# A change to a kernel

A Trainium2 kernel in raw Bass. Each change is traced through the code before it is run; then its result is given, and at the end why.

## The inputs

From the reference program:

~~~python
D_MODEL = 1024
BATCH = 1
SEQ = 256
DEPTH = 1
PLE_DIM = 256
DIFF_HEADS = 4
DIFF_HEAD_DIM = 64
DIFF_WIDTH = DIFF_HEADS * 2 * DIFF_HEAD_DIM
MOBA_HEADS = 8
MOBA_HEAD_DIM = 64
MOBA_WIDTH = MOBA_HEADS * MOBA_HEAD_DIM
MOBA_BLOCK = 256
MOBA_TOPK = 3
ROT_DIM = 16
ROPE_THETA = 500000.0
Q_CHUNK = 128
N_BRANCHES = 2
IN_COLS = 4 * DIFF_WIDTH + 4 * MOBA_WIDTH + N_BRANCHES * D_MODEL
EPS = 1e-6
SUBLN_EPS = 1e-5
D_MIX = D_MODEL
HEAD_DIM = 64
NSA_HEADS = 8
NSA_KV_HEADS = 2
NSA_WIDTH = NSA_HEADS * HEAD_DIM
KV_W = NSA_KV_HEADS * HEAD_DIM
CONV_GROUPS = 8
CONV_WIDTH = D_MIX - NSA_WIDTH
CONV_K = 3
CMP_BLK = 32
CMP_STRIDE = 16
SEL_BLK = 64
SEL_TOPN = 8
WINDOW = 512
Q_BLK = 64
FORCE_SCORE = 1e4
REL_BUCKETS = 32
REL_MAX_DIST = 128
PEER_HEADS = 8
PEER_NKEYS = 128
PEER_EXPERTS = PEER_NKEYS * PEER_NKEYS
PEER_QDIM = 128
PEER_TOPK = 16
PEER_CHUNK = 128
IN_COLS_2 = sum(IN_SIZES)
SPLIT_POINTS = tuple(int(v) for v in np.cumsum(IN_SIZES)[:-1])
def setup_inputs(seed=0):
    out = dict(first_inputs(seed))
    for name, value in second_inputs(seed + 1).items():
        if name != "x":
            out[name + "_2"] = value
    return out
def setup_inputs(seed=0):
    import zlib
    import numpy as np
    out = dict(_drawn_inputs(seed))
    spreads = {}
    factors = {'norm_g': 4.678,
     'lambda_k1': 6.171,
     'lambda_q2': 6.301,
     'lambda_k2': 2.765,
     'subln_g': 8.0,
     'ln_ffn_g_2': 4.019,
     'cmp_pe_k_2': 8.0,
     'cmp_pe_v_2': 3.416,
     'norm_attn_g_2': 4.507,
     'norm_conv_g_2': 4.831}
    for name, (base, spread) in spreads.items():
        noise = np.random.default_rng([zlib.crc32(name.encode()), seed]).standard_normal(out[name].shape)
        drawn = base * np.exp(spread * noise) if base else spread * noise
        out[name] = __import__('jax').numpy.asarray(drawn.astype(out[name].dtype))
    for name, factor in factors.items():
        out[name] = (out[name] * factor).astype(out[name].dtype)
    return out
~~~

## The kernel

This version passes the check below. Parts that the changes do not touch are left out, as marked.

~~~python
from contextlib import ExitStack
import numpy as np
import concourse.bass as bass
from concourse import mybir
F32 = mybir.dt.float32
F32R = mybir.dt.float32r
BF16 = mybir.dt.bfloat16
U32 = mybir.dt.uint32
ALU = mybir.AluOpType
ACT = mybir.ActivationFunctionType
AX = mybir.AxisListType.X
P = 128
T = 256
TT = T // P
D = 1024
KC = D // P
DH = 64
HEADS = 8
HALF = HEADS // 2
NKEYS = 128
TOPK = 16
NEG = -1e30
LOWEST = -3.0e38
LAM_INIT = 0.8 - 0.6 * float(np.exp(-0.3 * 0))
EPS, SUBLN_EPS = 1e-6, 1e-5
SCALE = DH ** -0.5
UBANKS = (0, 1, 6, 7)
SOFT_TILE, SEL_TILE = 40, 44
TILE_STEPS = 12
SOFT_STEP = 2 * TILE_STEPS + 2
TOPK_STEPS = SOFT_STEP + 3
CMP_N, CMP_PAD = (T - 32) // 16 + 1, 32
RING = 4
HSLOT = D // 2
# ... lines 35 to 89 left out
STEPS, SLOTS = plan()
NSLOT = len(SLOTS)
SLOT_AT = {}
for _n, (_s, _i) in enumerate(SLOTS):
    SLOT_AT.setdefault(_s, _n)
SPLIT = {_n: _k for _k, _n in enumerate(n for n, (s, _) in enumerate(SLOTS) if s[0] not in ("ple", "cmpk", "cmpv"))}
NSPLIT = len(SPLIT)
SLOT_OF_SPLIT = {_k: _n for _n, _k in SPLIT.items()}
POOL_TILES = 48
QUADS = T // 4
# ... lines 100 to 105 stand in the diff
                  ("attn_g", 4), ("conv_g", 4), ("subln_g", 1), ("conv_w", 12), ("b_mod", 48),
                  ("lam", 256), ("rel", 8)):
    PAR[_name] = (_at, _at + _w)
    _at += _w
# ... lines 110 to 112 left out
for _name, _w in (("ident", P), ("perm", P), ("cos", T), ("sin", T), ("mask", TRI), ("iota", P),
# ... lines 114 to 117 left out
def block_program(nc, x_t, p_t, params, consts, weights, c_rows, mods, w2k, w2v, pe, keys, u_t, v_rows, final_rows,
                  bias_dram, g_dram, out_t):
    with ExitStack() as ctx:
        def sb(name, shape, dt=F32):
            return ctx.enter_context(nc.sbuf_tensor(name, shape, dt))
        def sem(name):
            return ctx.enter_context(nc.semaphore(name))
        psum = ctx.enter_context(nc.psum_tensor("psum", [P, 8, 512], F32))
        arena = sb("arena", [P, P, T])
        ring = sb("ring", [P, RING, D])
        xres = sb("xres", [P, KC, T])
# ... lines 129 to 132 left out
        s_sb = sb("s_sb", [P, TT * 2 * HEADS * NKEYS])
        par = sb("par", [P, NPAR])
        ident = sb("ident", [P, P])
        iota = sb("iota", [P, P])
        ones = sb("ones", [P, P])
# ... lines 138 to 140 left out
        std = sb("std", [P, T])
        rstd = sb("rstd", [P, T])
# ... lines 143 to 155 left out
        def flat(a, n):
            return arena[:, a:a + n, :].rearrange("p a b -> p (a b)")
        QK, RAW, DV, MV, SIL, SIG, OT = 0, 16, 32, 36, 40, 48, 64
# ... lines 159 to 163 left out
        XT, GROW, LROW, DIAG, YG = 0, 8, 12, 16, 20
# ... lines 165 to 172 left out
        sel = flat(100, 3).rearrange("p (i k j) -> p i k j", i=TT, k=3)
# ... lines 174 to 190 left out
        def ex_of(p):
            return flat(EX + 3 * (p % 2), 3).rearrange("p (m c) -> p m c", m=2)
        def pt_of(p):
            return flat(PT + 3 * (p % 3), 3).rearrange("p (m c) -> p m c", m=2)
        bias_rows = flat(SC, 12).rearrange("p (h j) -> p h j", h=HEADS)
        def scores_of(i):
            n = 2 * HEADS * NKEYS
            return s_sb[:, n * i:n * i + n].rearrange("p (m h k) -> p m h k", m=2, h=HEADS)
# ... lines 199 to 212 stand in the diff
        diag = flat(DIAG, 4).rearrange("p (c k) -> p c k", c=KC)
        y_gated = flat(YG, 8).rearrange("p (i d) -> p i d", i=TT)
        def y_bank(i, b):
            return psum[:, 2 + 2 * i + b, :]
        def half_of(b):
            return slice(b * HSLOT, b * HSLOT + HSLOT)
# ... lines 219 to 232 left out
        slot_in = [sem(f"slot_in{i}") for i in range(RING)]
# ... lines 234 to 247 left out
        lo0_done = sem("lo0_done")
        lo1_done = sem("lo1_done")
        lo2_done = sem("lo2_done")
        half_used = sem("half_used")
# ... lines 252 to 291 left out
        topk_step = sem("topk_step")
        picked = sem("picked")
        soft_exp = sem("soft_exp")
        act_done = sem("act_done")
# ... lines 296 to 305 stand in the diff
        g_in = sem("g_in")
        weighted = sem("weighted")
        act_hi = sem("act_hi")
        act_lo = sem("act_lo")
        y_done = sem("y_done")
        xt_done = sem("xt_done")
        xt_read = sem("xt_read")
        diag_done = sem("diag_done")
        gate_row_done = sem("gate_row_done")
        gate_row_read = sem("gate_row_read")
# ... lines 316 to 355 left out
        AT = {s: n for n, s in enumerate(a_order)}
# ... lines 357 to 403 left out
        NHALF = n_half
# ... lines 405 to 426 left out
        def _(sp):
            def load_slot(n):
                if n >= RING:
                    if n - RING in SPLIT:
                        k = SPLIT[n - RING]
                        sp.wait_ge(lo0_done, k + 1)
                        sp.wait_ge(lo1_done, k + 1)
                    else:
                        who, value = freer(n - RING)
                        sp.wait_ge(who, value)
                sp.dma_start(ring[:, n % RING, :], weights[n]).then_inc(slot_in[n % RING], 16)
            sp.dma_start(xres[:, :, :], x_t).then_inc(x_in, 16)
            sp.dma_start(par[:, :], params).then_inc(x_in, 16)
            load_slot(0)
            load_slot(1)
            for name, dst in (("ident", ident[:, :]), ("iota", iota[:, :]), ("valid", valid[:, :]),
                              ("cos", cos_t), ("sin", sin_t), ("mask", mask), ("perm", perm)):
                sp.dma_start(dst, consts[:, CST[name][0]:CST[name][1]]).then_inc(small_in, 16)
            sp.dma_start(rel_c[0:33, :], consts[0:33, CST["rev"][0]:CST["fwd"][1]]).then_inc(small_in, 16)
            sp.dma_start(blk(PTOK, 2), p_t).then_inc(small_in, 16)
            sp.dma_start(c_act, c_rows).then_inc(small_in, 16)
# ... lines 448 to 450 left out
            for n in range(RING, NSLOT):
                if n == first2:
                    sp.wait_ge(x_ready, KC)
                    sp.dma_start(w2s[:, 0, :], w2k).then_inc(cmp_in, 16)
                    sp.dma_start(w2s[:, 1, :], w2v).then_inc(cmp_in, 16)
                    for w in range(2):
                        sp.dma_start(win_of(w)[:, 2, :], pe[w]).then_inc(cmp_in, 16)
                load_slot(n)
            def load_tile(src, base, s, n, waits):
                for who, value in waits:
                    sp.wait_ge(who, value)
                sp.dma_start(ring[:, (base + s) % RING, :], src[n]).then_inc(slot_in[(base + s) % RING], 16)
# ... lines 463 to 470 left out
            with sp.Fori(spill_from // RING, (spill_from + QUADS) // RING) as it:
                for s in range(RING):
                    n = it * RING + s
                    load_tile(u_t, NSLOT, s, n, ((lo1_done, NSPLIT + n - RING + 1),))
                    if s % 2:
                        sp.wait_ge(g_read, n - spill_from + 1)
                        at = (it * 2 + s // 2 - spill_from // 2) * (8 * GRP)
                        sp.dma_start(g_dram[:, :, bass.ds(at, 8 * GRP)],
                                     stage[:, s // 2].rearrange("p r t g -> p r (t g)")).then_inc(spilled[s // 2], 16)
            def reload(j):
                sp.dma_start(s_sb[:, :], g_dram[:, j, :]).then_inc(g_in, 16)
            for n in range(spill_from + QUADS, P):
                load_tile(u_t, NSLOT, n % RING, n, ((lo1_done, NSPLIT + n - RING + 1),))
                if n == spill_from + QUADS:
                    for i in range(2):
                        sp.wait_ge(spilled[i], 16 * (QUADS // 4))
                    sp.wait_ge(route_done, QUADS)
                    reload(0)
            def load_v_group(j, more):
# ... lines 490 to 508 stand in the diff
                sp.dma_start(out_t[k // 2][:, half_of(k % 2)], x_rows[:, k // 2, half_of(k % 2)]).then_inc(stored, 16)
            sp.wait_ge(stored, 16 * 4)
        @block.tensor
        def _(pe_):
# ... lines 513 to 524 left out
            def mm(out, lhs, rhs, start, stop, **kw):
                return nc.tensor.matmul(out, lhs, rhs, start=start, stop=stop, **kw)
# ... lines 527 to 575 left out
            for s in STEPS:
# ... lines 577 to 626 left out
                elif kind == "proj":
                    base = 0 if s[1] in FIRST1 + FILL1 else 8
# ... lines 629 to 639 left out
                elif kind == "scores":
# ... lines 641 to 643 left out
                    if p < 8:
                        pe_.wait_ge(rope_done, 16)
                        pe_.wait_ge(v_read, VT[("proj", "mv", 3)] + 1)
                        base = QK if p < 4 else QK + 8
# ... lines 648 to 781 left out
                elif kind == "route":
                    pe_.wait_ge(peer_in, 16)
                    pe_.wait_ge(v_read, NVB)
                    for x in range(4):
                        i, first = x // 2, 4 * (x % 2)
                        if x >= 2:
                            pe_.wait_ge(key_read, x - 1)
                        for m in range(2):
                            for j in range(4):
                                hd = first + j
                                pe_.wait_ge(a_read, filled("wq", hd))
                                last = mm(psum[:, 2 + 2 * (x % 2) + m, j * P:j * P + P],
# ... lines 794 to 800 stand in the diff
                out = psum[:, UBANKS[s % 4], 0:T]
                for b in range(2):
# ... lines 803 to 812 stand in the diff
                    last.then_inc(act_done if b else half_used, 1)
# ... lines 814 to 848 stand in the diff
                k = NSPLIT + P + s
                pe_.wait_ge(act_hi, n + 1)
                pe_.wait_ge(act_lo, n + 1)
                for b in range(2):
                    pe_.wait_ge(hi_done, 2 * (NSPLIT + P + n) + b + 1)
# ... lines 854 to 860 stand in the diff
                        mm(out, h_hi[:, s % 4, t], w1, first, False)
                        mm(out, h_lo[:, s % 4, t], w1, False, False)
                        last = mm(out, h_hi[:, s % 4, t], w0, False, final)
                    last.then_inc(y_done if b else half_used, 1)
            def turn_residual():
                pe_.wait_ge(act_read, P)
                for k in range(4):
                    for c in range(4):
                        nb, t = 4 * (k % 2) + c, slice(P * (k // 2), P * (k // 2) + P)
                        last = nc.tensor.transpose(psum[:, UBANKS[k], c * P:c * P + P], xres[:, nb, t], ident[:, :])
                    last.then_inc(xt_done, 1)
            def spread_gate():
                pe_.wait_ge(diag_done, 1)
                pe_.wait_ge(xt_read, 4)
                for b in range(2):
                    mm(psum[:, UBANKS[b], :], ones[:, :], diag[:, 4 * b:4 * b + 4, :].rearrange("p c k -> p (c k)"), True, True)\
                        .then_inc(gate_row_done, 1)
            for s in range(4):
                v_tile(s, s, s == 0, False)
            with pe_.Fori(1, 6) as it:
                for s in range(4):
                    v_tile(s, it * 4 + s, False, False)
            turn_residual()
# ... lines 884 to 892 left out
        def _(act):
            def empty(n, dst, func=ACT.Copy, cols=None, **kw):
                act.wait_ge(a_done, n + 1)
                src = abuf(n) if cols is None else abuf(n)[:, 0:cols]
                nc.scalar.activation(dst, src, func, **kw).then_inc(a_read, 1)
            def square(src, dst, done):
                nc.scalar.activation(dst, src, ACT.Square).then_inc(done, 1)
# ... lines 900 to 909 left out
            def high(half, src):
                nc.scalar.activation(w_hi[:, half, :], src, ACT.Copy).then_inc(hi_done, 1)
# ... lines 912 to 918 left out
            def high_u(s, n, first):
                for b in range(2):
                    act.wait_ge(slot_in[(NSLOT + s) % RING], slot_count(NSLOT + s, n - s))
                    if first:
                        act.wait_ge(*half_free[NSPLIT - 2 + s, b])
                    elif b:
                        act.wait_ge(act_done, n - 1)
                    else:
                        act.wait_ge(half_used, NHALF + n - 1)
                    at = b * HSLOT
                    high((2 * (NSPLIT + s) + b) % 4, ring[:, (NSLOT + s) % RING, at:at + HSLOT])
            def high_parts(kind, chunks):
                for c in chunks:
                    src, made, free = part_of(kind, c)
                    act.wait_ge(*made)
                    act.wait_ge(*free)
                    nc.scalar.activation(h_hi[:, c, :], src, ACT.Copy).then_inc(part_hi, 1)
# ... lines 936 to 951 left out
            for s in STEPS:
# ... lines 953 to 974 left out
                elif kind == "norm":
# ... lines 976 to 990 left out
                    if k != 1:
                        first = {0: 0, 2: 8, 3: 16}[k]
# ... lines 993 to 1011 left out
                elif kind == "proj" and s[1] in ("kc", "vc"):
                    act.wait_ge(a_done, AT[s] + 1)
                    win = win_of(0 if s[1] == "kc" else 1)
                    for g in range(2):
                        src = abuf(AT[s])[DH * g:DH * g + DH, :]
# ... lines 1017 to 1079 left out
                elif kind in ("cmpk1", "cmpv1"):
# ... lines 1081 to 1083 left out
                    else:
                        n = AT[s + (1,)]
                        act.wait_ge(a_done, n + 1)
                        for r in range(4):
                            rows = slice(32 * r, 32 * r + 32)
# ... lines 1089 to 1091 left out
                elif kind == "cmps":
                    act.wait_ge(cmp_vec, 4)
                    nc.scalar.activation(flat(CSC, 2), flat(CSC, 2), ACT.Exp).then_inc(cmp_exp, 1)
# ... lines 1095 to 1106 left out
                elif kind == "route":
                    for n in range(2):
                        high_u(n, n, True)
                    for x in range(4):
                        i, first = x // 2, 4 * (x % 2)
# ... lines 1112 to 1116 left out
            def gelu(s, n):
                act.wait_ge(act_done, n + 1)
                nc.scalar.activation(arena[:, n, :], psum[:, UBANKS[s % 4], 0:T], ACT.Gelu_apprx_tanh)\
                    .then_inc(act_read, 1)
# ... lines 1121 to 1131 left out
            act.wait_ge(topk_step, SOFT_STEP)
            nc.scalar.activation(blk(106), blk(106), ACT.Exp).then_inc(soft_exp, 1)
            u_loop(SOFT_TILE, POOL_TILES + COPY_LAG)
            act.wait_ge(sel_done, 1)
            def copy_quad(s, q, more):
                if s % 2 == 0 and more is not None:
# ... lines 1138 to 1145 stand in the diff
                gelu(s + 2, first + s - 2)
                copy_quad(s, s, None)
            with act.Fori(first // 4 + 1, (first + QUADS) // 4) as it:
                for s in range(4):
                    high_u(s, it * 4 + s, False)
                    gelu(s + 2, it * 4 + s - 2)
                    copy_quad(s, it * 4 + s - first, it - first // 4)
# ... lines 1153 to 1155 left out
            def high_v(s, n, first):
                for b in range(2):
                    act.wait_ge(slot_in[(NSLOT + P + s) % RING], slot_count(NSLOT + P + s, n - s))
                    if first:
                        act.wait_ge(*((half_used, NHALF + P + n - 1), (act_done, P + n - 1))[b])
                    elif b:
                        act.wait_ge(y_done, n - 1)
                    else:
                        act.wait_ge(half_used, NHALF + P + n - 1)
# ... lines 1165 to 1188 stand in the diff
                    act.wait_ge(y_done, 24)
                    nc.scalar.activation(x_rows[:, k // 2, half_of(k % 2)], psum[:, UBANKS[k], :], ACT.Copy).then_inc(xt_read, 1)
                if n in (40, 41):
                    b = n - 40
                    act.wait_ge(gate_row_done, b + 1)
                    nc.scalar.activation(gate_row[:, half_of(b)], psum[:, UBANKS[b], :], ACT.Copy).then_inc(gate_row_read, 1)
            act_tiles(48, P)
            nc.scalar.activation(small[:, 60:62], eps_c[:, :], ACT.Sqrt)
            for k in range(4):
                act.wait_ge(x3_ready, k + 1)
                nc.scalar.activation(y_gated[:, k // 2, half_of(k % 2)], x_rows[:, k // 2, half_of(k % 2)], ACT.Square,
                                     accum_out=small[:, 16 + k:17 + k]).then_inc(row_squared, 1)
            act.wait_ge(row_ssq, 1)
            nc.scalar.activation(small[:, 22:24], small[:, 20:22], ACT.Sqrt, scale=1.0 / D, bias=eps_c[:, 0:1])\
                .then_inc(row_std, 1)
        @block.gpsimd
        def _(pool):
            def low(k, half, src, hi_value, done):
                pool.wait_ge(hi_done, hi_value)
                nc.gpsimd.tensor_tensor(w_lo[:, half, :], src, w_hi[:, half, :].bitcast(F32), ALU.subtract)\
                    .then_inc(done, 1)
            def load_mod(m):
                if m >= 2:
                    pool.wait_ge(mod_done, m - 1)
                pool.dma_start(flat(MODR[24 <= m < 40] + 4 * (m % 2), 4), mods[m]).then_inc(mod_in[m % 2], 16)
            k_lo = 0
            for s in STEPS:
                kind = s[0]
                while k_lo <= ahead(s):
                    src = ring[:, SLOT_OF_SPLIT[k_lo] % RING, HSLOT:D]
                    low(k_lo, (2 * k_lo + 1) % 4, src, 2 * k_lo + 2, lo1_done)
                    k_lo += 1
                if kind in WIDE:
                    for j in range(KC):
                        while k_lo <= ahead_in(s, j):
                            src = ring[:, SLOT_OF_SPLIT[k_lo] % RING, HSLOT:D]
# ... lines 1225 to 1252 left out
                elif kind == "proj" and s[1] in rope_blocks:
# ... lines 1254 to 1256 left out
                    nc.gpsimd.tensor_tensor(blk(QK + b), blk(RAW + b), cos_t, ALU.mult).then_inc(cos_done, 1)
# ... lines 1258 to 1273 left out
                elif kind == "conv":
                    for b in s[1:]:
                        pool.wait_ge(a_read, filled("proj", f"ch{b}"))
                        nc.gpsimd.tensor_tensor(blk(CONV + 4 + b), blk(CONV + 4 + b), blk(CONV + 8 + b), ALU.mult)\
                            .then_inc(z_done, 1)
                    for b in s[1:]:
                        pool.wait_ge(conv_step, 3 * b + 3)
                        nc.gpsimd.tensor_tensor(blk(OT + b), blk(PROD + b), blk(CONV + b), ALU.mult)\
                            .then_inc(conv_done, 1)
                elif s == ("mix", 0):
# ... lines 1284 to 1312 stand in the diff
            def bc(ap, shape):
                return ap.to_broadcast(shape)
            def inverse(std_value, ready):
                dve.wait_ge(a_read, std_value)
                v.reciprocal(rstd[:, :], std[:, :]).then_inc(rstd_ready, 1)
                dve.wait_ge(rstd_ready, ready)
            def low(half, src, hi_value):
                dve.wait_ge(hi_done, hi_value)
                v.tensor_tensor(w_lo[:, half, :], src, w_hi[:, half, :].bitcast(F32), ALU.subtract)\
                    .then_inc(lo0_done, 1)
            def modulation(m):
# ... lines 1324 to 1327 left out
                v.tensor_tensor_reduce(junk, flat(MODR[24 <= m < 40] + 4 * (m % 2), 4), c_act, 1.0, pcol("b_mod", m),
                                       ALU.mult, ALU.add, mod[:, m:m + 1]).then_inc(mod_done, 1)
            def rope(b):
# ... lines 1331 to 1333 left out
                v.tensor_tensor(tmp, vbuf(n), sin_t, ALU.mult).then_inc(v_read, 1)
# ... lines 1335 to 1337 left out
            v.memset(ones[:, :], 1.0).then_inc(const_set, 1)
# ... lines 1339 to 1351 left out
            for s in STEPS:
# ... lines 1353 to 1359 left out
                if kind == "small":
# ... lines 1361 to 1366 left out
                    v.tensor_tensor(small[:, 4:5], small[:, 3:4], small[:, 2:3], ALU.subtract).then_inc(lam_step, 1)
# ... lines 1368 to 1374 left out
                    for i in range(TT):
                        src = psum[:, 7, 8 * (1 - i) * HEADS:(8 * (1 - i) + CMP_N) * HEADS]
# ... lines 1377 to 1386 left out
                elif kind == "norm":
# ... lines 1388 to 1417 left out
                    first = {0: 0, 2: 8, 3: 16}[k]
# ... lines 1419 to 1437 left out
                elif kind == "proj" and s[1] in ("dv", "mv"):
                    rows = flat(DV if s[1] == "dv" else MV, 4).rearrange("p (i n) -> p i n", i=TT)
# ... lines 1440 to 1539 left out
                elif kind == "cmps":
# ... lines 1541 to 1544 left out
                    for g in range(2):
                        src = psum[:, 6 + g, 0:T].rearrange("p (i c) -> p i c", i=TT)
# ... lines 1547 to 1619 left out
            for i in range(TT):
# ... lines 1621 to 1650 left out
                for k in range(2):
                    dve.wait_ge(picked, 4 * i + k + 1)
                    v.tensor_tensor(cmp_of(k), cmp_of(k), bc(top_f[:, k, :, :].unsqueeze(2), [P, HEADS, TOPK, TOPK]),
                                    ALU.mult).then_inc(picked, 1)
                for k in range(2):
                    dve.wait_ge(picked, 4 * i + k + 3)
# ... lines 1657 to 1663 stand in the diff
            dve.wait_ge(topk_step, at + 1)
            v.tensor_tensor(best, best, bc(gsum[:, 0, :].unsqueeze(2), [P, TT * HEADS, TOPK]), ALU.subtract)\
                .then_inc(topk_step, 1)
            dve.wait_ge(soft_exp, 1)
            v.tensor_reduce(gsum[:, 1, :], best, AX, ALU.add).then_inc(topk_step, 1)
            dve.wait_ge(topk_step, at + 3)
            v.reciprocal(gsum[:, 2, :], gsum[:, 1, :]).then_inc(topk_step, 1)
            dve.wait_ge(topk_step, at + 4)
            for i in range(TT):
                last = v.tensor_tensor(sel[:, i, 2, :].rearrange("p (h k) -> p h k", h=HEADS), best_v[:, i, :, :],
# ... lines 1674 to 1717 stand in the diff
                half = (2 * (NSPLIT + P + s) + 1) % 4
                v.tensor_tensor(w_lo[:, half, :], ring[:, (NSLOT + P + s) % RING, HSLOT:D], w_hi[:, half, :].bitcast(F32),
                                ALU.subtract).then_inc(lo1_done, 1)
# ... lines 1721 to 1743 stand in the diff
            dve.wait_ge(y_done, P)
            for k in range(5):
                if k < 4:
                    cols = half_of(k % 2)
                    v.tensor_tensor(y_gated[:, k // 2, cols], y_bank(k // 2, k % 2), gate_row[:, cols], ALU.mult)\
                        .then_inc(y_scaled, 1)
                if k:
                    dve.wait_ge(y_scaled, k)
                    x = x_rows[:, (k - 1) // 2, half_of((k - 1) % 2)]
                    v.tensor_tensor(x, x, y_gated[:, (k - 1) // 2, half_of((k - 1) % 2)], ALU.add).then_inc(x3_ready, 1)
# ... lines 1754 to 1772 left out
    put("iota", np.tile(np.arange(P, dtype=np.float32), (P, 1)))
# ... lines 1774 to 1777 left out
    for base in (0, DH):
# ... lines 1779 to 1802 left out
    at = np.cumsum([0, 512, 128, 128, 128, 128, 128, 128, 24, 512, 512, 512])
# ... lines 1804 to 1838 left out
        elif k in ("cmpk", "cmpv"):
# ... lines 1840 to 1845 left out
def kernel(**inputs):
# ... lines 1847 to 1865 left out
    arrays = {
# ... lines 1867 to 1877 left out
        "u_t": x["peer_u_2"][0].reshape(P, P, KC, P).transpose(1, 3, 2, 0).reshape(P, P, D),
        "v_rows": x["peer_v_2"][0].reshape(P, P, D).transpose(1, 0, 2),
        "final_rows": np.tile(x["ln_final_g_2"][None, :], (P, 1)),
    }
    nc = bacc.Bacc("TRN2", target_bir_lowering=False, num_devices=1)
# ... lines 1883 to 1889 stand in the diff
    r = run_bass_kernel_spmd(nc, [arrays], core_ids=[0])
    return r.results[0]["out_t"].reshape(1, T, D)
~~~

## The check

Each version is built for the chip and then run in the instruction-level simulator with its race detector on. The run must end, and the outputs must be finite and agree with the reference within bounds. A version can fail by a data race, a semaphore race, a deadlock, NaN or inf, wrong values, a read of memory that it has not written, or a refusal by the build. The simulator fills memory that was never written with NaN and refuses most reads of bytes that still belong to an earlier tile.

## Change 1, to the kernel above

~~~diff
--- before.py
+++ after.py
@@ -100,6 +100,7 @@
 COPY_LAG = 4
 GRP = 16
 GROUPS = P // GRP
+LATE = (P - POOL_TILES) // GRP
 PAR = {}
 _at = 0
 for _name, _w in (("norm_g", 8), ("final_g", 8), ("ln_mix_g", 8), ("ln_ffn_g", 8), ("ln_final_g", 8),
@@ -199,14 +200,14 @@
         def cmp_of(k):
             return flat(P - 16 + 8 * k, 8).rearrange("p (h k a) -> p h k a", h=HEADS, k=TOPK)
         ring_keys = flat(120, 4).rearrange("p (h k) -> p h k", h=HEADS)
-        def quads(a):
-            return a.bitcast(BF16).rearrange("p (b t k) -> p b t k", b=2, t=4)
-        hot1, hot2 = quads(flat(120, 2)), quads(s_sb[:, 0:512])
-        wgt = [quads(flat(122 + 2 * x, 2)) for x in range(3)]
-        sel_w = [s_sb[:, 512 + 128 * x:640 + 128 * x].bitcast(BF16) for x in range(3)]
-        rest = [s_sb[:, 1024 + T * x:1024 + T * x + T] for x in range(2)]
-        sel_1, sel_2 = std, rstd
-        stage = s_sb[:, 2048:4096].rearrange("p (b r t g) -> p b r t g", b=2, r=GROUPS, t=8)
+        hot1 = flat(112, 4).rearrange("p (b t k) -> p b t k", b=2, t=4)
+        wgt = flat(116, 4).rearrange("p (b t k) -> p b t k", b=2, t=4)
+        sel_2, sel_w = s_sb[:, 0:T], s_sb[:, T:2 * T]
+        def late_of(bank):
+            return bank.rearrange("p (t r g) -> p t r g", t=4, r=GROUPS)[:, :, GROUPS - LATE:GROUPS, :]
+        def early_of(bank):
+            return bank.rearrange("p (t n) -> p n t", t=4)[:, 0:POOL_TILES, :]
+        stage = s_sb[:, 1024:1024 + 2 * LATE * 8 * GRP].rearrange("p (b r t g) -> p b r t g", b=2, r=LATE, t=8)
         g_back = s_sb[:, :].rearrange("p (t g) -> p g t", g=GRP)
         x_rows = flat(XT, 8).rearrange("p (i d) -> p i d", i=TT)
         gate_row, final_row = flat(GROW, 4), flat(LROW, 4)
@@ -296,10 +297,9 @@
         act_read = sem("act_read")
         sel_done = sem("sel_done")
         sel_read = sem("sel_read")
-        hot2_ready = sem("hot2_ready")
         hot1_ready = sem("hot1_ready")
-        wgt0_ready = sem("wgt0_ready")
         wgt_ready = sem("wgt_ready")
+        early_weighted = sem("early_weighted")
         route_done = sem("route_done")
         g_read = sem("g_read")
         spilled = [sem(f"spilled{i}") for i in range(2)]
@@ -490,19 +490,16 @@
                 for s in range(GRP):
                     n = j * GRP + s
                     load_tile(v_rows, NSLOT + P, s, n, ((lo1_done, NSPLIT + P + n - RING + 1),))
-                    if s == 0 and more == 2:
-                        sp.wait_ge(weighted, GRP // 2)
-                        reload(1)
                     if s == GRP - 1 and more:
-                        sp.wait_ge(weighted, j * (GRP // 2) + GRP)
-                        reload(j + 2)
-            load_v_group(0, 2)
+                        sp.wait_ge(weighted, j * (GRP // 2) + GRP // 2)
+                        reload(j + 1)
+            load_v_group(0, 1)
             load_v_group(1, 1)
             sp.wait_ge(y_done, 16)
             sp.dma_start(final_row, final_rows).then_inc(final_row_in, 16)
-            with sp.Fori(2, GROUPS - 2) as j:
+            with sp.Fori(2, LATE - 1) as j:
                 load_v_group(j, 1)
-            with sp.Fori(GROUPS - 2, GROUPS) as j:
+            with sp.Fori(LATE - 1, GROUPS) as j:
                 load_v_group(j, 0)
             for k in range(4):
                 sp.wait_ge(out_ready, k + 1)
@@ -794,7 +791,7 @@
                                           blk(QP + hd)[DH * m:DH * m + DH, P * i:P * i + P],
                                           ring_keys[DH * m:DH * m + DH, hd, :], True, True)
                         last.then_inc(key_done, 1)
-            def u_tile(s, n, first, by_pool):
+            def u_tile(s, n, first):
                 k = NSPLIT + s
                 if not first:
                     pe_.wait_ge(act_read, n - 3)
@@ -803,10 +800,8 @@
                     pe_.wait_ge(hi_done, 2 * (NSPLIT + n) + b + 1)
                     if b:
                         pe_.wait_ge(lo1_done, NSPLIT + n + 1)
-                    elif by_pool:
+                    else:
                         pe_.wait_ge(lo2_done, n + 1)
-                    else:
-                        pe_.wait_ge(lo0_done, NSPLIT + n - POOL_TILES + 1)
                     for c4 in range(4):
                         c = 4 * b + c4
                         last = split_mms(out, (2 * k + b) % 4, c4 * P, (h_hi[:, c, :], h_lo[:, c, :]), c == 0, c == KC - 1)
@@ -814,35 +809,33 @@
             def u_tiles(a, b):
                 with pe_.Fori(a // 4, b // 4) as it:
                     for s in range(4):
-                        u_tile(s, it * 4 + s, False, b <= POOL_TILES)
+                        u_tile(s, it * 4 + s, False)
             pe_.wait_ge(a_read, NA)
             for s in range(4):
-                u_tile(s, s, True, True)
+                u_tile(s, s, True)
             u_tiles(4, SEL_TILE)
             pe_.wait_ge(topk_step, TOPK_STEPS)
             for k in range(3):
                 for i in range(TT):
-                    last = nc.tensor.transpose(psum[:, 4 + k // 2, ((k % 2) * TT + i) * P:((k % 2) * TT + i + 1) * P],
-                                               sel[:, i, k, :], ident[:, :])
+                    at = ((k % 2) * TT + i) * P
+                    last = nc.tensor.transpose(psum[:, 4 + k // 2, at:at + P], sel[:, i, k, :], ident[:, :])
             last.then_inc(sel_done, 1)
             u_tiles(SEL_TILE, POOL_TILES)
             def quad(s, q, first):
                 pe_.wait_ge(hot1_ready, q + 1)
-                pe_.wait_ge(wgt0_ready, q + 1)
                 pe_.wait_ge(wgt_ready, q + 1)
                 if not first:
-                    pe_.wait_ge(g_read, q - 3)
+                    pe_.wait_ge(g_read, q - 1)
+                    pe_.wait_ge(early_weighted, q - 1)
                 for j in range(4):
-                    out = psum[:, 2 + s, j * P:j * P + P]
-                    for x in range(3):
-                        last = mm(out, hot1[:, s % 2, j, :], wgt[x][:, s % 2, j, :], x == 0, x == 2)
+                    last = mm(psum[:, 2 + s % 2, j * P:j * P + P], hot1[:, s % 2, j, :], wgt[:, s % 2, j, :], True, True)
                 last.then_inc(route_done, 1)
             for s in range(4):
-                u_tile(s, POOL_TILES + s, False, False)
-                quad(s, s, True)
+                u_tile(s, POOL_TILES + s, False)
+                quad(s, s, s < 2)
             with pe_.Fori(POOL_TILES // 4 + 1, (POOL_TILES + QUADS) // 4) as it:
                 for s in range(4):
-                    u_tile(s, it * 4 + s, False, False)
+                    u_tile(s, it * 4 + s, False)
                     quad(s, it * 4 + s - POOL_TILES, False)
             u_tiles(POOL_TILES + QUADS, P)
             def v_tile(s, n, first, final):
@@ -854,7 +847,7 @@
                     if b:
                         pe_.wait_ge(lo1_done, NSPLIT + P + n + 1)
                     else:
-                        pe_.wait_ge(lo0_done, NSPLIT + P - POOL_TILES + n + 1)
+                        pe_.wait_ge(lo0_done, NSPLIT + n + 1)
                     w1, w0 = (w[:, (2 * k + b) % 4, :] for w in (w_hi, w_lo))
                     for i in range(TT):
                         out, t = y_bank(i, b), slice(P * i, P * i + P)
@@ -1138,8 +1131,7 @@
                     act.wait_ge(spilled[s // 2], 16 * more)
                 act.wait_ge(route_done, q + 1)
                 dst = stage[:, s // 2, :, 4 * (s % 2):4 * (s % 2) + 4, :].rearrange("p r t g -> p t r g")
-                src = psum[:, 2 + s, :].rearrange("p (t r g) -> p t r g", t=4, r=GROUPS)
-                nc.scalar.activation(dst, src, ACT.Copy).then_inc(g_read, 1)
+                nc.scalar.activation(dst, late_of(psum[:, 2 + s % 2, :]), ACT.Copy).then_inc(g_read, 1)
             first = POOL_TILES + COPY_LAG
             for s in range(4):
                 high_u(s, first + s, False)
@@ -1165,24 +1157,26 @@
                     at = b * HSLOT
                     high((2 * (NSPLIT + P + s) + b) % 4, ring[:, (NSLOT + P + s) % RING, at:at + HSLOT])
             def high_act(s, n, count, first):
-                act.wait_ge(weighted, count)
+                if count is not None:
+                    act.wait_ge(weighted, count)
                 if first:
-                    act.wait_ge(act_done, P)
+                    act.wait_ge(early_weighted, QUADS)
+                    act.wait_ge(half_used, NHALF + P)
                 else:
                     act.wait_ge(y_done, n - 3)
                 nc.scalar.activation(h_hi[:, s, :], arena[:, n, :], ACT.Copy).then_inc(act_hi, 1)
             for s in range(4):
                 high_v(s, s, s < 2)
-                high_act(s, s, s // 2 + 1, True)
+                high_act(s, s, None, True)
             def act_tiles(a, b):
                 with act.Fori(a // 4, b // 4) as it:
                     for s in range(4):
                         high_v(s, it * 4 + s, False)
-                        high_act(s, it * 4 + s, it * 2 + s // 2 + 1, False)
+                        high_act(s, it * 4 + s, None if b <= POOL_TILES else it * 2 + s // 2 + 1 - POOL_TILES // 2, False)
             act_tiles(4, 28)
             for n in range(28, 48):
                 high_v(n % 4, n, False)
-                high_act(n % 4, n, n // 2 + 1, False)
+                high_act(n % 4, n, None, False)
                 if n < 32:
                     k = n - 28
                     act.wait_ge(xt_done, k + 1)
@@ -1284,29 +1278,13 @@
                     pool.wait_ge(masked_done, 8)
                     pool.wait_ge(rope_done, 16)
                     pool.dma_start(ring_keys, keys).then_inc(peer_in, 16)
-            def low_tile(base, s, n, both):
-                src = ring[:, (NSLOT + base + s) % RING, :]
-                k = NSPLIT + base + s
-                if both:
-                    low(k, 2 * k % 4, src[:, 0:HSLOT], 2 * (NSPLIT + base + n) + 1, lo2_done)
-                else:
-                    pool.wait_ge(lo0_done, NSPLIT + base - POOL_TILES + n + 1)
-                low(k, (2 * k + 1) % 4, src[:, HSLOT:D], 2 * (NSPLIT + base + n) + 2, lo1_done)
-            with pool.Fori(0, POOL_TILES // 4) as it:
+            def low_tile(s, n):
+                src, k = ring[:, (NSLOT + s) % RING, :], NSPLIT + s
+                low(k, 2 * k % 4, src[:, 0:HSLOT], 2 * (NSPLIT + n) + 1, lo2_done)
+                low(k, (2 * k + 1) % 4, src[:, HSLOT:D], 2 * (NSPLIT + n) + 2, lo1_done)
+            with pool.Fori(0, P // 4) as it:
                 for s in range(4):
-                    low_tile(0, s, it * 4 + s, True)
-            with pool.Fori(POOL_TILES // 4, (POOL_TILES + QUADS) // 4) as it:
-                for s in range(4):
-                    low_tile(0, s, it * 4 + s, False)
-                    q = it * 4 + s - POOL_TILES
-                    pool.wait_ge(hot2_ready, q + 1)
-                    for x in (1, 2):
-                        w = sel_w[x][:, bass.ds(q * 4, 4)].unsqueeze(2).to_broadcast([P, 4, P])
-                        last = nc.gpsimd.tensor_tensor(wgt[x][:, s % 2, :, :], hot2[:, s % 2, :, :], w, ALU.mult)
-                    last.then_inc(wgt_ready, 1)
-            with pool.Fori((POOL_TILES + QUADS) // 4, P // 4) as it:
-                for s in range(4):
-                    low_tile(0, s, it * 4 + s, False)
+                    low_tile(s, it * 4 + s)
         @block.vector
         def _(dve):
             v = nc.vector
@@ -1657,7 +1635,6 @@
                     last = v.tensor_reduce(sel[:, i, k, :].rearrange("p (h k) -> p h k", h=HEADS), cmp_of(k), AX, ALU.add)
                 last.then_inc(topk_step, 1)
                 dve.wait_ge(topk_step, at + 3)
-            low_u = lambda s, n: low(2 * (NSPLIT + s) % 4, ring[:, (NSLOT + s) % RING, 0:HSLOT], 2 * (NSPLIT + n) + 1)
             at = 2 * TILE_STEPS
             best = best_v[:, :, :, :].rearrange("p i h k -> p (i h) k")
             v.tensor_copy(gsum[:, 0, :], best[:, :, 0]).then_inc(topk_step, 1)
@@ -1674,44 +1651,35 @@
                                        bc(gsum[:, 2, HEADS * i:HEADS * i + HEADS].unsqueeze(2), [P, HEADS, TOPK]), ALU.mult)
             last.then_inc(topk_step, 1)
             dve.wait_ge(sel_done, 1)
-            v.tensor_copy(sel_1[:, :], psum[:, 4, 0:T])
-            v.tensor_copy(sel_2[:, :], psum[:, 4, T:2 * T])
-            v.tensor_copy(sel_w[0], psum[:, 5, 0:T]).then_inc(sel_read, 1)
-            dve.wait_ge(sel_read, 1)
-            for x, whole in enumerate((psum[:, 5, 0:T], rest[0])):
-                v.tensor_tensor(rest[x], whole, sel_w[x], ALU.subtract).then_inc(sel_read, 1)
-                dve.wait_ge(sel_read, 2 * x + 2)
-                v.tensor_copy(sel_w[x + 1], rest[x]).then_inc(sel_read, 1)
-                dve.wait_ge(sel_read, 2 * x + 3)
-            def one_hots(s, q, first):
-                def of(x):
-                    return bc(x[:, bass.ds(q * 4, 4)].unsqueeze(2), [P, 4, P])
-                if not first:
+            v.tensor_copy(sel_2, psum[:, 4, T:2 * T]).then_inc(sel_read, 1)
+            v.tensor_copy(sel_w, psum[:, 5, 0:T]).then_inc(sel_read, 1)
+            dve.wait_ge(sel_read, 2)
+            def one_hots(q):
+                if q >= 2:
                     dve.wait_ge(route_done, q - 1)
-                columns = bc(iota[:, :].unsqueeze(1), [P, 4, P])
-                v.tensor_tensor(hot2[:, s % 2, :, :], columns, of(sel_2), ALU.is_equal).then_inc(hot2_ready, 1)
-                v.tensor_tensor(hot1[:, s % 2, :, :], columns, of(sel_1), ALU.is_equal).then_inc(hot1_ready, 1)
-                dve.wait_ge(hot2_ready, q + 1)
-                v.tensor_tensor(wgt[0][:, s % 2, :, :], hot2[:, s % 2, :, :], of(sel_w[0]), ALU.mult)\
-                    .then_inc(wgt0_ready, 1)
-            for s in range(4):
-                low_u(s, POOL_TILES + s)
-                one_hots(s, s, s < 2)
-            with dve.Fori(POOL_TILES // 4 + 1, (POOL_TILES + QUADS) // 4) as it:
-                for s in range(4):
-                    low_u(s, it * 4 + s)
-                    one_hots(s, it * 4 + s - POOL_TILES, False)
-            with dve.Fori((POOL_TILES + QUADS) // 4, P // 4 - 2) as it:
-                for s in range(4):
-                    low_u(s, it * 4 + s)
+                rows = iota[:, :].unsqueeze(1).to_broadcast([P, 4, P])
+                v.tensor_tensor(hot1[:, q % 2, :, :], rows, bc(psum[:, 4, 4 * q:4 * q + 4].unsqueeze(2), [P, 4, P]), ALU.is_equal)\
+                    .then_inc(hot1_ready, 1)
+                for t in range(4):
+                    at = 4 * q + t
+                    last = v.tensor_scalar(wgt[:, q % 2, t, :], iota[:, :], sel_2[:, at:at + 1], sel_w[:, at:at + 1],
+                                           ALU.is_equal, ALU.mult)
+                last.then_inc(wgt_ready, 1)
+            def weigh_early(q):
+                dve.wait_ge(route_done, q + 1)
+                if q == 0:
+                    dve.wait_ge(act_read, POOL_TILES)
+                a = arena[:, 0:POOL_TILES, 4 * q:4 * q + 4]
+                v.tensor_tensor(a, early_of(psum[:, 2 + q % 2, :]), a, ALU.mult).then_inc(early_weighted, 1)
+            for q in range(QUADS):
+                one_hots(q)
+                if q >= 1:
+                    weigh_early(q - 1)
+            weigh_early(QUADS - 1)
             def weigh(j, k):
                 dve.wait_ge(g_in, j * 16 + 16)
-                a = arena[:, bass.ds(j * GRP + 2 * k, 2), :]
+                a = arena[:, bass.ds(POOL_TILES + j * GRP + 2 * k, 2), :]
                 v.tensor_tensor(a, a, g_back[:, 2 * k:2 * k + 2, :], ALU.mult).then_inc(weighted, 1)
-            dve.wait_ge(act_read, GRP)
-            for k in range(GRP // 2):
-                low_u(k % 4, P - GRP // 2 + k)
-                weigh(0, k)
             def low_v(s, n):
                 low(2 * (NSPLIT + P + s) % 4, ring[:, (NSLOT + P + s) % RING, 0:HSLOT], 2 * (NSPLIT + P + n) + 1)
                 dve.wait_ge(hi_done, 2 * (NSPLIT + P + n) + 2)
@@ -1721,23 +1689,29 @@
                 dve.wait_ge(act_hi, n + 1)
                 v.tensor_tensor(h_lo[:, s % 4, :], arena[:, n, :], h_hi[:, s % 4, :].bitcast(F32), ALU.subtract)\
                     .then_inc(act_lo, 1)
-            def low_group(j):
+            def low_group(j, more):
                 for s in range(GRP):
                     low_v(s, j * GRP + s)
-                    if 4 <= s < 12:
-                        weigh(j + 1, s - 4)
+                    if more and s in (4, 5, 7, 8, 10, 11, 13, 14):
+                        weigh(j, (4, 5, 7, 8, 10, 11, 13, 14).index(s))
+            dve.wait_ge(lo1_done, NSPLIT + P)
+            for s in range(2):
+                low_v(s, s)
             dve.wait_ge(act_read, P)
-            dve.wait_ge(lo1_done, NSPLIT + P)
-            with dve.Fori(0, 2) as j:
-                low_group(j)
+            for s in range(2, GRP):
+                low_v(s, s)
+                if s in (4, 5, 7, 8, 10, 11, 13, 14):
+                    weigh(0, (4, 5, 7, 8, 10, 11, 13, 14).index(s))
+            with dve.Fori(1, 2) as j:
+                low_group(j, True)
             dve.wait_ge(y_done, 28)
             for c in range(KC):
                 last = v.tensor_scalar(diag[:, c, :], ident[:, :], mod[:, 40 + c:41 + c], None, ALU.mult)
             last.then_inc(diag_done, 1)
-            with dve.Fori(2, GROUPS - 1) as j:
-                low_group(j)
-            for s in range(GRP):
-                low_v(s, (GROUPS - 1) * GRP + s)
+            with dve.Fori(2, LATE) as j:
+                low_group(j, True)
+            with dve.Fori(LATE, GROUPS) as j:
+                low_group(j, False)
             dve.wait_ge(xt_read, 4)
             dve.wait_ge(gate_row_read, 2)
             dve.wait_ge(final_row_in, 16)
@@ -1883,7 +1857,7 @@
     arrays = {k: np.ascontiguousarray(v) for k, v in arrays.items()}
     args = [nc.dram_tensor(k, v.shape, F32, kind="ExternalInput").ap() for k, v in arrays.items()]
     bias_dram = nc.dram_tensor("bias_rows", (P, HEADS, TRI), F32, kind="Internal").ap()
-    g_dram = nc.dram_tensor("routing_weights", (P, GROUPS, T * GRP), F32, kind="Internal").ap()
+    g_dram = nc.dram_tensor("routing_weights", (P, LATE, T * GRP), F32, kind="Internal").ap()
     out_t = nc.dram_tensor("out_t", (TT, P, D), F32, kind="ExternalOutput").ap()
     names = list(arrays)
     block_program(nc, **dict(zip(names, args)), bias_dram=bias_dram, g_dram=g_dram, out_t=out_t)
~~~

### Trace

1. Hunks in order.
- `LATE` = (128−48)//16 = 5.
- `hot1` = flat(112,4) and `wgt` = flat(116,4), now fp32; `sel_2`, `sel_w` in s_sb[0:512]; `late_of`, `early_of` bank views; `stage` = s_sb[1024:2304].
- Semaphores: `hot2_ready`, `wgt0_ready` removed, `early_weighted` added.
- SP: reload(j+1) after `weighted` ≥ 8j+8; the reloading loop ends at LATE−1.
- PE `u_tile` always waits `lo2_done`; `quad` uses banks 2+s%2, one fp32 matmul per token, waits `g_read`, `early_weighted` ≥ q−1.
- PE `v_tile`: `lo0_done` ≥ NSPLIT+n+1.
- ACT `copy_quad` reads `late_of(psum[:, 2 + s % 2, :])`.
- ACT `high_act`: new waits.
- Pool makes both low halves for all 128 u tiles.
- DVE: `low_u` removed; new `one_hots` reads bank 4; new `weigh_early` reads bank 2+q%2; `weigh` offset by 48; `low_group` reordered.
- `g_dram` is (P, 5, 4096).

2. Who touches the quad bank? PE writes `psum[:, 2 + s % 2, j * P:j * P + P]` for j = 0..3, the whole bank on all 128 partitions, then increments `route_done`. Two readers follow.
- ACT: `act.wait_ge(route_done, q + 1)`, then `nc.scalar.activation(dst, late_of(psum[:, 2 + s % 2, :]), ACT.Copy).then_inc(g_read, 1)`.
- DVE: `dve.wait_ge(route_done, q + 1)`, then `v.tensor_tensor(a, early_of(psum[:, 2 + q % 2, :]), a, ALU.mult).then_inc(early_weighted, 1)`.
ACT's first calls are copy_quad(s, s, None), and in the loop q = it·4+s−first with first = 52, so s%2 = q%2: the same bank as DVE. Columns: `late_of` takes r = 3..7, columns 48..127 of each token; `early_of` takes columns 0..47. The bytes are disjoint; bank and quadrants are the same.

3. Is either reader ordered after the other? q = 0, bank 2: DVE waits `route_done` ≥ 1 and `act_read` ≥ 48. With `gelu(s + 2, first + s - 2)`, ACT has issued gelu up to tile 50 before copy_quad(0); `act_read` 48 is gelu of tile 47, earlier than the copy. So DVE's wait does not cover the copy. ACT's waits in the trip that holds copy_quad(0) are slot_in, `half_used`, `act_done` ≥ 51 and `route_done` ≥ 1. `act_done` 51 is u_tile(50); on PE that comes after quad(0) and quad(1), both called with first true (`s < 2`), so they wait on no `early_weighted`. u_tile(50) waits `act_read`, `hi_done`, `lo2_done`, `lo1_done`, none from weigh_early. No chain leads from weigh_early(0) to the copy.

4. A middle trip, q = 10, bank 2. Before copy_quad(10) ACT runs gelu(60), waiting `act_done` ≥ 61. PE order: u_tile(58), quad(10), u_tile(59), quad(11), u_tile(60), quad(12). quad(11) waits `early_weighted` ≥ 10, which is weigh_early(9). weigh_early(10) is first awaited by quad(12), after u_tile(60). So the copy is ordered after weigh_early(9) only. The other way: DVE runs one_hots(11), waiting `route_done` ≥ 10, then weigh_early(10), waiting `route_done` ≥ 11. quad(10) waited `g_read` ≥ 9, which is copy_quad(8). weigh_early(10) is ordered after copy 8 only. At q = 63, bank 3, gelu(113) follows quad(63), which waited `early_weighted` ≥ 62, weigh_early(61). The gap is present on every quad.

5. Does read against read count? The Trainium skill, "PSUM — Partial Sum Buffer", states that two different engines on one bank and quadrant at once raise a collision error, ScalarE read with VectorE read included, whether the columns are the same or disjoint, and that guarding must go by bank and quadrant, not by address. In the passing version ACT alone read banks 2..5 in this phase. The change adds a second engine on the bank with no semaphore between them: an unordered PSUM bank conflict.

6. PE rewriting the bank. quad(q) waits `g_read` ≥ q−1 and `early_weighted` ≥ q−1, the two readers of quad q−2, which used the same bank. Closed by those two lines. Deadlock? copy_quad(0) needs `act_done` 51, and u_tile(50) precedes quad(2), which needs `g_read` 1. quad(2) needs weigh_early(0), after one_hots(1), which has no wait. one_hots(2) waits `route_done` ≥ 1. No cycle.

7. Bank 4 read in `one_hots`. Written by the transposes before `sel_done`; DVE waits `sel_done` ≥ 1. Quads no longer write banks 4 and 5, and UBANKS is (0,1,6,7). `y_bank(1, 0)` is bank 4; the first v_tile follows quad(63) on PE, which waited `hot1_ready` 64. One PSUM tensor input per instruction in both new DVE operations, and both pointer scalars are fp32. Legal and ordered.

8. `hot1`/`wgt` in arena rows 112..119. `cmp_of` covers rows 112..127, used by DVE before `topk_step`, and DVE waits on `topk_step` after the reduces. gelu(112) writes row 112 after `act_done` 113; u_tile(112) follows quad(63) on PE, and the Trainium skill's TensorE page states that matmuls start and end in program order. The boundary holds exactly. Double buffer: one_hots(q) waits `route_done` ≥ q−1, the reader q−2.

9. Counts. `lo2_done` now reaches 128; u_tile(127) waits 128. DVE's `lo0_done` has NSPLIT before the v phase, so low_v(n) gives NSPLIT+n+1, as v_tile waits. SP frees a u slot on `lo1_done`; both pool halves read the slot in order, and the second carries the increment. `weighted`: groups 0..4 give 40; high_act(127) waits it=31, 62+1+1−24 = 40; n=48 waits 24+1−24 = 1. Reloads: reload(0), then j = 0,1,2,3 give 1..4; `g_in` 80 matches weigh(4). reload(j+1) waits 8j+8, all of weigh(j). reload(0) overwrites `sel_2` after `route_done` 64. The counts agree.

10. Start of the v phase. high_act first waits `early_weighted` 64 for rows 0..47, and `half_used` ≥ NHALF+128 rather than `act_done` 128. It writes h_hi[s], s = 0..3, read by the b=0 half (c = 0..3) of u_tile(127), which increments `half_used`. Chunks 4..7 are untouched. DVE writes h_lo[s] after `act_hi`, which inherits that wait. weigh(0) on rows 48.. follows `act_read` ≥ 128. Parts of `low_v` are left out, so its other waits cannot be checked. `stage` is 1280 floats, g_dram spill r = 5 matches LATE.

11. Weighing. Shapes, counts and buffer reuse close. The one open fault is steps 2 to 5: ACT's copy and DVE's multiply read the same PSUM bank, 2 or 3, on all quadrants, both released by `route_done` ≥ q+1, with no order between them on any of 64 quads, first at q = 0. No earlier refusal or deadlock was found in the printed lines. The forecast is a data race through a PSUM bank conflict; the remaining doubt is whether the detector flags two reads of disjoint columns.

Verdict before the run: it fails with a data race (chance of passing: 25 in 100).

### Result

The version failed with a data race.

~~~text
PsumBankConflict: PSUM bank conflict (core 0): Activation READ(psum) and the earlier DVE READ(psum) both use PSUM bank 2, partitions 0-31, and nothing orders them: the earlier instruction is DVE instruction #847 and engine Activation is only synchronized with DVE instructions through #846.
Prior Instruction I-11453 : DVE TensorTensor wait:S[act_read]>=48 out=[dt.float32@arena_set:[[32768, 128], [256, 48], [1, 4]]] in=[dt.float32@psum_set+1024:[[4096, 128], [1, 48], [128, 4]], dt.float32@arena_set:[[32768, 128], [256, 48], [1, 4]]] op=AluOpType.mult  update:S[early_weighted]++1
Current Instruction I-8825 : ACT Activation wait:S[route_done]>=1 out=[dt.float32@s_sb_set+1024:[[4096, 128], [16, 4], [128, 5], [1, 16]]] in=[dt.float32@psum_set+1072:[[4096, 128], [128, 4], [1, 80]], 0, 1, 0] func=ActivationFunctionType.Copy  update:S[g_read]++1
~~~

## Trying a fix

Steps 2 to 5 already found this fault. The message's DVE TensorTensor, releasing `early_weighted`, is `weigh_early(0)`; its Activation, releasing `g_read`, is `copy_quad(0)`. Both read PSUM bank 2. A wait on `g_read` at `q + 1` before each `weigh_early(q)` orders every pair.

~~~diff
--- before.py
+++ after.py
@@ -1667,4 +1667,5 @@
                 last.then_inc(wgt_ready, 1)
             def weigh_early(q):
+                dve.wait_ge(g_read, q + 1)
                 dve.wait_ge(route_done, q + 1)
                 if q == 0:
~~~

`weigh_early(q)` now follows `copy_quad(q)`, and `quad(q + 2)` still waits for both readers. The copy needs `act_done` 51 + q, hence PE through `quad(q + 1)`; that needs `one_hots(q + 1)`, issued before this multiply, and only `weigh_early(q - 1)`. No cycle appears. ACT alone increments `g_read`, so its count is safe. A later fault in the v phase or wrong values could still have been hidden. Chance of passing: 77 in 100.

The patched version passed the check.

The run confirms the added wait closes the bank conflict and that none of the checked faults appears behind it; the patched version was not run on a chip. It cures the fault and keeps the whole change. It gives up the freedom to multiply a quad before ACT's lagging copy. `act.wait_ge(early_weighted, q + 1)` in `copy_quad` is another place. For q = 63 there is no `quad(q + 1)`; PE's `u_tile(113)` then follows `quad(63)`.

## Why change 1 failed

The deciding rule comes from the Trainium skill, "PSUM — Partial Sum Buffer": two engines on one bank and quadrant at once collide, read against read and disjoint columns included. In the original kernel the copy met no such conflict, because it was the only reader of the quad banks in that phase.

A chip would be harmed when the reads overlap: the page reports status 1004 and mostly wrong data for colliding readers.

The trace in hindsight. Steps 2, 3 and 5 decided it, with the right cause. The run settles step 11's doubt: two reads of disjoint columns are flagged. The pass of the patched version agrees with step 11 that this was the one open fault.

Step 4's counts hold. The last `weigh_early` that the copy follows is q−1 at q = 10 but q−2 at q = 63, and none at q = 0.

Step 10 is wrong in "Parts of `low_v` are left out": the function is printed whole across two hunks and the three kernel lines between them, and its waits are on `hi_done` and `act_hi`. This did not bear on the verdict.

To carry over. When a change gives a PSUM bank a second reader on another engine, and both readers touch the same 32-partition quadrant, check that a semaphore chain orders the two readers against each other. A shared wait on the producer does not order them, and disjoint columns in the same bank and quadrant do not help.
